# A change to a kernel

A Trainium2 kernel in raw Bass. Each change is traced through the code before it is run; then its result is given, and at the end why.

## The inputs

From the reference program:

~~~python
D_MODEL = 1024
BATCH = 1
SEQ = 128
DEPTH = 2
DEC_BATCH = 1
DEC_SEQ = 512
PAST_LEN = 128
GRID_W = 64
N_BRANCH = 3
BRANCH_W = D_MODEL // 2
HY_ORDER = 2
HY_WIDTH = BRANCH_W
HY_POS_BANDS = 16
HY_POS_DIM = 1 + 2 * HY_POS_BANDS
HY_FILT_HIDDEN = 64
HY_DECAY_TARGET = 1e-2
HY_FAST_DECAY = 0.3
HY_SLOW_DECAY = 1.5
NA_HEADS = 8
NA_HEAD_DIM = BRANCH_W // NA_HEADS
NA_WIN_ROWS = 8
NA_WIN_COLS = 16
DA_HEADS = 8
DA_HEAD_DIM = BRANCH_W // (2 * DA_HEADS)
DA_V_DIM = 2 * DA_HEAD_DIM
D_FF = -(-(8 * D_MODEL) // (3 * 256)) * 256
IN_W = 3 * HY_WIDTH + 3 * BRANCH_W + 3 * BRANCH_W + N_BRANCH * D_MODEL
ROPE_BASE = 10000.0
EPS = 1e-6
Q_BLOCK = 128
NEG_INF = -1e30
kernel_name = 'hybrid_diffusion_trunk_step'
~~~

The reference program's inputs, by name, type and shape:

~~~text
x_prompt: float32 [1, 128, 1024]
x_sample: float32 [1, 512, 1024]
cache_na_k: float32 [1, 2, 128, 8, 64]
cache_na_v: float32 [1, 2, 128, 8, 64]
cache_da_k: float32 [1, 2, 128, 8, 64]
cache_da_v: float32 [1, 2, 128, 8, 64]
c: float32 [1, 1024]
c_ctx: float32 [1024]
w_ada: float32 [2, 1024, 6144]
b_ada: float32 [2, 6144]
norm_mix: float32 [2, 1024]
norm_ffn: float32 [2, 1024]
w_in: float32 [2, 1024, 7680]
hy_conv_w: float32 [2, 3, 1536]
hy_conv_b: float32 [2, 1536]
hy_filt_w1: float32 [2, 33, 64]
hy_filt_b1: float32 [2, 64]
hy_filt_w2: float32 [2, 64, 64]
hy_filt_b2: float32 [2, 64]
hy_filt_w3: float32 [2, 64, 2048]
hy_filt_freq: float32 [2, 64]
hy_bias: float32 [2, 2, 512]
na_rpb: float32 [2, 8, 15, 31]
da_lambda: float32 [2, 4, 32]
da_subln: float32 [2, 64]
w_lift: float32 [2, 3, 512, 1024]
w_out: float32 [2, 1024, 1024]
w_ffn_in: float32 [2, 1024, 5632]
w_ffn_out: float32 [2, 2816, 1024]
norm_final: float32 [1024]
~~~

## The kernel

This version passes the check below. Parts that the changes do not touch are left out, as marked.

~~~python
import math
from contextlib import ExitStack
import numpy as np
import concourse.bass as bass
from concourse import mybir
F32 = mybir.dt.float32
F32R = mybir.dt.float32r
BF16 = mybir.dt.bfloat16
ALU = mybir.AluOpType
ACT = mybir.ActivationFunctionType
AX = mybir.AxisListType.X
DEPTH = 2
D = 1024
KD = D // 128
# ... lines 15 to 17 left out
HALF = T // 2
NT = T // 128
BW = 512
KB = BW // 128
HEADS = 8
GW = 64
ROWS = L // GW
BLK = 16
DFF = 2816
KF = DFF // 128
KFH = KF // 2
FEAT = 33
HID = 64
# ... lines 31 to 35 left out
N_UHY, N_NA, N_DA, N_MERGE, N_OUT = 12, 12, 12, 36, 8
N_FIN, N_FOUT = 2 * KFH, KFH
S_UHY = 0
S_NA = S_UHY + N_UHY
# ... lines 40 to 43 left out
S_FFN = S_OUT + N_OUT
# ... lines 45 to 56 stand in the diff
P_BADA, P_NMIX, P_NFFN, P_CW, P_CB, P_HB, P_END = 0, 48, 56, 64, 100, 112, 120
# ... lines 58 to 61 left out
def build(nc, a):
    ctx = ExitStack()
    with ctx:
        def sem(name):
            return ctx.enter_context(nc.semaphore(name))
# ... lines 67 to 77 left out
        ident = keep("ident", [128, 128], F32)
        identb = keep("identb", [128, 128], BF16)
        ones = keep("ones", [128, 128], F32)
# ... lines 81 to 89 left out
        mraw = keep("mraw", [128, 2 * N_ADA], F32)
# ... lines 91 to 102 left out
        def at(name, kib, shape, dt=F32):
            size = int(np.prod(shape[1:])) * (2 if dt == BF16 else 4)
            off = base + int(round(kib * 1024))
            assert off % 4 == 0 and off + size <= nc.sbuf_usable_end, (name, off + size)
            return nc.alloc_sbuf_tensor_at(name, list(shape), dt, offset=off)
# ... lines 108 to 128 left out
        fw3 = at("fw3", 135.5, [128, 2, 2, BW])
# ... lines 130 to 143 stand in the diff
        zeo = at("zeo", 92, [128, KB, 2, L // 2])
        yhy_lo = at("yhy_lo", 40, [128, KB, T], F32R)
# ... lines 146 to 155 left out
        yna_lo = at("yna_lo", 60.5, [128, KB, T], F32R)
        nav = at("nav", 71, [128, NT, BW])
        nao = at("nao", 81, [128, NT, BW])
        ncv = at("ncv", 93, [128, BW])
        nckT = at("nckT", 95, [128, KB, 128])
        bexp = at("bexp", 111.5, [128, HEADS, 5, 128])
        NRPB = 7 * 31 + 48
        rpbr = at("rpbr", 131.5, [128, HEADS, NRPB])
# ... lines 164 to 167 left out
        yda_hi = at("yda_hi", 71, [128, KB, T], F32R)
        yda_lo = at("yda_lo", 81, [128, KB, T], F32R)
# ... lines 170 to 185 left out
        ahi = at("ahi", 57.5, [128, KFH, T], F32R)
        alo = at("alo", 86, [128, KFH, T], F32R)
        silu = [at(f"silu{i}", 114.5 + 2.5 * i, [128, T]) for i in range(2)]
        gact = [at(f"gact{i}", 119.5 + 2.5 * i, [128, T]) for i in range(2)]
        xo = at("xo", 57.5, [128, KD, T])
        PS = ctx.enter_context(nc.psum_tensor("PS", [128, 8, 512], F32))
        PSF = PS[:, :, :].rearrange("p b n -> p (b n)")
        conds = nc.dram_tensor("conds", [128, 2, D], F32, kind="Internal").ap()
        part = nc.dram_tensor("part", [4, 128, 2, T], F32, kind="Internal").ap()
        spectra = nc.dram_tensor("spectra", [DEPTH, 2, NT, 128, 3, BW], F32, kind="Internal").ap()
        def pair(p):
            return PS[:, 2 * p:2 * p + 2, 0:HALF]
        def halves(ap):
            return ap.rearrange("p (h n) -> p h n", h=2)
# ... lines 200 to 213 left out
        s_csig = sem("cond_sigmoid")
        s_cs = sem("cond_silu")
# ... lines 216 to 225 left out
        s_l1in = sem("filter_larger")
        s_l1 = sem("filter_l1")
        s_fold = sem("filter_folded")
        s_sp = sem("spectrum_sum")
# ... lines 230 to 238 stand in the diff
        s_ss = sem("square_sums")
# ... lines 240 to 246 left out
        s_uraw = sem("uhy_raw")
# ... lines 248 to 262 left out
        s_nve = sem("na_v_kept")
        s_ncache = sem("na_cache_in")
# ... lines 265 to 273 left out
        s_yna = sem("yna_done")
# ... lines 275 to 278 left out
        s_dve = sem("da_v_kept")
# ... lines 280 to 295 left out
        s_yda = sem("yda_done")
# ... lines 297 to 312 left out
        s_fi = sem("ffn_in_sum")
        s_silu = sem("ffn_silu")
        s_gact = sem("ffn_product")
        s_ahi = sem("ffn_hi")
        s_act = sem("ffn_act")
        s_f = sem("ffn_out_sum")
        s_xf = sem("x_ffn_added")
        s_xo = sem("y_normed")
        per = {s.num: n for n, sems in (
# ... lines 322 to 326 left out
            (22, (s_fi, s_silu, s_gact, s_ahi, s_act)), (32, (s_hgate, s_hsig, s_hlift, s_hlused)), (8, (s_lift, s_lused, s_gate, s_sig)), (32, (s_dcache,)),
# ... lines 328 to 334 stand in the diff
        def nth(lay, s, n):
            return lay * per[s.num] + n
# ... lines 337 to 344 left out
        def _(sp):
# ... lines 346 to 359 left out
            def ada_load(m):
                j = m % ADA_SLOTS[0]
                if m >= ADA_SLOTS[0]:
                    sp.wait_ge(ada_used[0], m - ADA_SLOTS[0] + 1)
                sp.dma_start(ada[0][j][:, :], a["w_ada"][0, m]).then_inc(ada_in[0][j], 16)
# ... lines 365 to 369 left out
            for n in range(3):
# ... lines 371 to 379 stand in the diff
            for k in (0, 4):
# ... lines 381 to 384 left out
                sp.dma_start(a["y"][:, k:k + 2, HALF:T], xo[:, k:k + 2, HALF:T]).then_inc(s_out, 16)
# ... lines 386 to 391 stand in the diff
                    pool.wait_ge(w_hi, n - HI_ON_ACT.start + 1)
# ... lines 393 to 405 left out
        def _(pe):
            def tiles_of(lay, idx, work, ready=None):
                n = lay * STRIPS + idx
                wh, wl = whi[n % 2], wlo[n % 3]
                pe.wait_ge(w_split, n + 1)
                for t, (kt, hi, lo, p, start, stop, done) in enumerate(work):
                    if ready is not None and ready(t) is not None:
                        pe.wait_ge(*ready(t))
                    out = pair(p)
                    for m, (w, mv) in enumerate(((wh, hi), (wh, lo), (wl, hi))):
                        for h in range(2):
                            ins = pe.matmul(out[:, h, :], w[:, kt, :], mv[:, h * HALF:(h + 1) * HALF],
                                            start=start and m == 0, stop=stop and m == 2)
                            if t == m == h == 0:
                                ins.then_inc(w_used, 1)
                    if done is not None:
                        ins.then_inc(done, 1)
# ... lines 423 to 458 left out
            def h_work(p, done):
                return [(k, hhi[:, k, :], hlo[:, k, :], p, k == 0, k == KD - 1,
                         done if k == KD - 1 else None) for k in range(KD)]
# ... lines 462 to 481 left out
# ... lines 482 to 488 stand in the diff
                w, src = (par[0:FEAT, F_W1:F_W2], feats[:, :]) if n == 0 else (par[0:HID, F_W2:F_VEC], farg[0:HID, :])
# ... lines 490 to 507 left out
            def filter_norm(lay, o):
                pe.wait_ge(s_l1in, 2 * lay + o + 1)
                for seg, tiles in enumerate(((0,), (1, 2, 3, 4))):
                    for c in range(KB):
                        col = 16 * lay + 8 * o + 4 * seg + c
                        for i in tiles:
                            ins = pe.matmul(PS[:, 7, col:col + 1], tabs[:, 0, i, c * 128:(c + 1) * 128],
                                            ones[:, 0:1], start=(i == tiles[0]), stop=(i == tiles[-1]))
                ins.then_inc(s_l1, 1)
# ... lines 517 to 556 left out
            filter_spectra(0, 1, 1)
            filter_spectra(1, 0, 0)
# ... lines 559 to 572 stand in the diff
                for n in range(2, N_UHY):
                    if n >= 4:
                        pe.wait_ge(s_uraw, nth(lay, s_uraw, n - 3))
                    tiles_of(lay, S_UHY + n, h_work((n + 3) % 4, s_u))
                pe.wait_ge(s_tab, nth(lay, s_tab, 16 * 7))
                for o in range(2):
                    for i in range(NT):
# ... lines 580 to 590 stand in the diff
                            ins = pe.transpose(PS[:, i, c * 128:(c + 1) * 128], src, ident[:, :])
# ... lines 592 to 622 left out
                for n in range(8):
# ... lines 624 to 627 left out
                    tiles_of(lay, S_NA + n, h_work((n + 3) % 4, s_nq))
# ... lines 629 to 640 stand in the diff
# ... lines 641 to 648 left out
                    for out, r in heads:
                        pe.matmul(out[:, cache] if qb else out[:, 0:128], naq[r, ch, qb * 128:qb * 128 + 128],
                                  nckT[r, ch, :] if qb else nak[r, ch, 0:C], start=True, stop=True).then_inc(s_ns, 1)
                def na_turn(n):
# ... lines 653 to 658 stand in the diff
                        ins = pe.transpose(PS[:, 4 + n % 2, i * 128:(i + 1) * 128],
                                           nap[n % 2][:, i * 128:(i + 1) * 128], ident[:, :])
# ... lines 661 to 684 left out
# ... lines 685 to 699 stand in the diff
                pe.wait_ge(s_dqe, nth(lay, s_dqe, 8))
# ... lines 701 to 707 stand in the diff
# ... lines 708 to 729 left out
                def da_scores(n):
# ... lines 731 to 733 left out
# ... lines 734 to 739 stand in the diff
# ... lines 740 to 758 left out
                def da_pv(n):
# ... lines 760 to 764 left out
                    for r, (i, v) in enumerate(vs):
# ... lines 766 to 771 stand in the diff
# ... lines 772 to 780 left out
                    for j in range(j0 + 2 * more // 3, j0 + more):
                        merge_step(j)
                for j in range(steps_before(40), 384):
# ... lines 784 to 793 stand in the diff
# ... lines 794 to 821 left out
                for f in range(2):
                    s0 = S_FFN + f * (N_FIN + N_FOUT)
                    if f == 0:
                        first_strips(lay, s0, (0, 1), (None, s_fi), 2 * lay + 1, None)
                    for j in range(1 - f, KFH):
                        c = f * KFH + j
                        if c >= 2:
                            pe.wait_ge(s_gact, nth(lay, s_gact, c - 1))
# ... lines 830 to 845 stand in the diff
                        if work:
                            tiles_of(lay, s1 + st, work, lambda t: (s_act, nth(
                                lay, s_act, f * KFH + st * KD + t + 1)) if st * KD + t < KFH else None)
                    if f:
                        work = [(lay * STRIPS + s1 + st, kt, ahi[:, k, :], alo[:, k, :])
# ... lines 851 to 856 left out
        def _(act):
# ... lines 858 to 885 left out
            def ada_load(s, n, lm):
                j = n % ADA_SLOTS[s]
                if n >= ADA_SLOTS[s]:
                    act.wait_ge(ada_used[s], n - ADA_SLOTS[s] + 1)
                act.dma_start(ada[s][j][:, :], a["w_ada"][lm]).then_inc(ada_in[s][j], 16)
# ... lines 891 to 904 left out
            def taps_abs(lay, o):
                u = 2 * lay + o
                act.wait_ge(s_hev, 10 * u + 10)
                if u:
                    act.wait_ge(s_l1, u)
                for d in range(2):
# ... lines 911 to 916 stand in the diff
                A(fbias[:, lay, :], vec[:, 0:2], ACT.Copy, scale=vec[:, 2:3])
            act.drain()
# ... lines 919 to 924 left out
# ... lines 925 to 930 stand in the diff
# ... lines 931 to 961 left out
            for u in range(2 * DEPTH):
                for n in range(12):
# ... lines 964 to 968 left out
# ... lines 969 to 988 stand in the diff
# ... lines 989 to 993 left out
            for lay in range(DEPTH):
# ... lines 995 to 1018 left out
                for o in range(2):
# ... lines 1020 to 1033 left out
                    for c in range(KB):
# ... lines 1035 to 1040 left out
                        if o == 1:
                            act.wait_ge(s_zn, nth(lay, s_zn, 4 * o + c + 1))
                            if c == 0:
                                act.wait_ge(s_z, nth(lay, s_z, 10))
# ... lines 1045 to 1057 stand in the diff
                        act.wait_ge(w_used, n)
                        A(whi[n % 2][:, :, :], wraw[n % 3][:, :, :], ACT.Copy).then_inc(w_hi, 1)
                for n in range(8):
                    strip_hi(lay * STRIPS + S_NA + n + 1)
# ... lines 1062 to 1070 stand in the diff
                    strip_hi(lay * STRIPS + S_NA + n + 1)
                act.wait_ge(s_nv, nth(lay, s_nv, 1))
                for i in range(NT):
                    A(nav[:, i, :], PS[:, i, :], ACT.Copy).then_inc(s_nve, 1)
                act.wait_ge(s_nve, nth(lay, s_nve, 1))
                act.dma_start(a["new_na_v"][lay], nav[:, 0, :]).then_inc(s_ko, 16)
                for n in range(40):
# ... lines 1078 to 1082 left out
                    src = PS[:, n % 4, 0:nk] if qb == 0 else nap[n % 2][:, 0:nk]
                    A(nap[n % 2][:, 0:nk], src, ACT.Exp, bias=mx[:, n % 2:n % 2 + 1], scale=-1.0,
                      accum_out=sums[:, 0, n:n + 1]).then_inc(s_np, 1)
# ... lines 1086 to 1097 stand in the diff
                    act.wait_ge(s_dq, nth(lay, s_dq, n + 1))
                    if n >= 2:
# ... lines 1100 to 1105 stand in the diff
                for i in range(NT):
                    A(dav[:, i, :], PS[:, i, :], ACT.Copy).then_inc(s_dve, 1)
                act.wait_ge(s_dve, nth(lay, s_dve, 1))
# ... lines 1109 to 1161 left out
# ... lines 1162 to 1168 stand in the diff
                    for m in range(2):
# ... lines 1170 to 1173 left out
                        A(halves(sig[m][:, :]), pair(2 + m), ACT.Sigmoid).then_inc(s_sig, 1)
# ... lines 1175 to 1183 left out
                act.dma_start(cond[2][:, :, :], conds).then_inc(s_cond[1], 16)
                for k in range(ADA_SLOTS[2]):
                    ada_load(2, LATE0[lay] + k, late[k])
                for f in range(2):
                    for j in range(KFH):
                        c = f * KFH + j
# ... lines 1190 to 1198 stand in the diff
                    if f == 0:
# ... lines 1200 to 1209 left out
        def _(dve):
            V = nc.vector
            def add_squares(nrm, i):
                k, cols = (i, slice(0, T)) if i < KD - 1 else (KD - 1, slice((i - 7) * HALF, (i - 6) * HALF))
                sq, ssum = (sq_later, ssum_later) if nrm else (sq_first, ssum_first)
                dve.wait_ge(s_sq, 9 * nrm + i + 1)
                dve.drain()
                if k == 1:
                    V.tensor_tensor(ssum[:, :], sq[0][:, :], sq[1][:, :], ALU.add).then_inc(s_ssa, 2)
                else:
                    V.tensor_tensor(ssum[:, cols], ssum[:, cols], sq[k % 2][:, cols], ALU.add).then_inc(s_ssa, 1)
            def norm_recip(nrm, h):
                dve.wait_ge(s_rt, 2 * nrm + h + 1)
                V.reciprocal(rcol[:, h, :], rcol[:, h, :])
# ... lines 1224 to 1230 stand in the diff
                if k == 0:
# ... lines 1232 to 1256 left out
            def ada_dot(s, n, m):
                j = n % ADA_SLOTS[s]
                dve.wait_ge(ada_in[s][j], 16 * (n // ADA_SLOTS[s] + 1))
                for c in range(2):
                    dve.drain()
                    ins = V.tensor_tensor_reduce(adap[s][:, :], ada[s][j][:, :], cond[s][:, c, :], 1.0, 0.0,
                                                 ALU.mult, ALU.add, mraw[:, 2 * m + c:2 * m + c + 1])
                ins.then_inc(ada_used[s], 1)
            def modulation(lay, m0, m1):
                dve.drain()
                V.tensor_tensor(mod[:, m0:m1, :], mraw[:, 2 * m0:2 * m1].rearrange("p (m s) -> p m s", s=2),
                                pars[:, lay, P_BADA + m0:P_BADA + m1].unsqueeze(2).broadcast_to([128, m1 - m0, 2]),
                                ALU.add)
                dve.drain()
# ... lines 1271 to 1305 left out
            def filter_fold(lay, o, half):
                u = 2 * lay + o
                if u:
                    dve.wait_ge(s_sp, 12 * (u - 1) + (12 if half else N_A))
                near, far = taps[:, o, half, 0:2, :], taps[:, o, half, 2:4, :]
                for i, op in ((0, ALU.subtract if half else ALU.add), (1, ALU.add if half else ALU.subtract)):
                    ins = V.tensor_tensor(fold4[:, 2 * half + i], near, far, op)
                ins.then_inc(s_fold, 1)
            def filter_larger(lay, o):
                dve.wait_ge(s_abs, 2 * lay + o + 1)
                V.tensor_tensor(tabs[:, 0], tabs[:, 0], tabs[:, 1], ALU.max).then_inc(s_l1in, 1)
            def filter_linv(lay):
                dve.wait_ge(s_l1, 2 * lay + 2)
                V.reciprocal(linvs[:, lay], PS[:, 7, 16 * lay:16 * lay + 16])
            def dots(m0, m1):
                for m in range(m0, m1):
                    ada_dot(0, m, m)
            for lay in range(DEPTH):
                V.memset(hid[lay][HID:128, :], 0.0)
            filter_arg(0, 0)
# ... lines 1326 to 1363 stand in the diff
            dve.drain()
            for lay in range(DEPTH):
# ... lines 1366 to 1386 left out
                for o in range(2):
# ... lines 1388 to 1399 left out
                    for c in range(KB):
# ... lines 1401 to 1419 left out
                        else:
                            dve.wait_ge(s_yhi, nth(lay, s_yhi, c + 1))
                            V.tensor_tensor(yhy_lo[:, c, 0:C], t[:, 0:C], yhy_hi[:, c, 0:C], ALU.subtract)
# ... lines 1423 to 1428 stand in the diff
                        off = 16 * d
                        src = rpbr[:, h, off:off + 7 * 31 + 16]
                        V.tensor_scalar(bexp[:, h, 1 + d, :].rearrange("p (r c) -> p r c", r=ROWS),
                                        grid_rows(src), -1.0, None, ALU.mult)
                dve.drain()
# ... lines 1434 to 1457 left out
                def na_out(qb):
                    dve.wait_ge(s_npv, nth(lay, s_npv, 8 * qb + 8))
                    V.reciprocal(rsum[:, 0, 8 * qb:8 * qb + 8], sums[:, 0, 8 * qb:8 * qb + 8])
                    dve.drain()
                    V.tensor_tensor(nao[:, qb, :].rearrange("p (h d) -> p h d", h=HEADS),
                                    PS[:, 6 + qb % 2, :].rearrange("p (h d) -> p h d", h=HEADS),
# ... lines 1464 to 1471 stand in the diff
# ... lines 1472 to 1480 left out
# ... lines 1481 to 1487 stand in the diff
                    V.tensor_tensor(lamt[:, 32 * d:32 * d + 32], lam4[:, 2 * d, :], lam4[:, 2 * d + 1, :], ALU.mult)
                dve.drain()
# ... lines 1490 to 1492 left out
                V.scalar_tensor_tensor(lamt[:, 68:69], lamt[:, 67:68], rep[:, R_LI:R_LI + 1], lamt[:, 66:67],
# ... lines 1494 to 1499 stand in the diff
                    V.tensor_copy(dst[:, n % 4, 0:C], r[:, 0:C])
                    V.tensor_tensor(dst[:, n % 4, C:T], r[:, C:T], ropec[:, :], ALU.mult)
                    dve.drain()
                    V.tensor_tensor(dsw[:, :], dsw[:, :], ropes[:, :], ALU.mult)
                    dve.drain()
# ... lines 1505 to 1511 left out
                def da_diff(n):
# ... lines 1513 to 1521 left out
                    V.scalar_tensor_tensor(p1[:, lo:640], p2[:, lo:640], c, p1[:, lo:640],
                                           ALU.mult, ALU.add).then_inc(s_da, 1)
                def da_out(n):
                    qb, h = n // HEADS, n % HEADS
# ... lines 1526 to 1531 stand in the diff
                    if r < 4:
                        return
                    m, cols = (r - 4) // 2, slice(r % 2 * HALF, (r % 2 + 1) * HALF)
                    dve.wait_ge(s_hlift, nth(lay, s_hlift, 4 * g + r - 3))
                    dve.wait_ge(s_hsig, nth(lay, s_hsig, 4 * g + r - 3))
                    lift = PS[:, 5 + e % 3, 0:HALF]
                    if g % 2 == 0:
                        if g:
                            dve.wait_ge(s_spill, nth(lay, s_spill, 8 * g))
                        V.tensor_tensor(hacc[:, m, cols], hsig[m][:, cols], lift, ALU.mult).then_inc(s_hlused, 1)
                    else:
                        V.tensor_tensor(hsig[m][:, cols], hsig[m][:, cols], lift, ALU.mult)
                        dve.drain()
                        V.tensor_tensor(hacc[:, m, cols], hacc[:, m, cols], hsig[m][:, cols],
                                        ALU.add).then_inc(s_hlused, 1)
# ... lines 1547 to 1567 left out
                dve.drain()
# ... lines 1569 to 1583 stand in the diff
# ... lines 1584 to 1595 left out
                def add_to_x(m, p, gate, done, hs=(0, 1)):
                    for h in hs:
                        for sgm, cols in SEGMENTS[h]:
                            ins = V.scalar_tensor_tensor(
                                x[:, m, cols], PS[:, 2 * p + h, cols.start - h * HALF:cols.stop - h * HALF],
                                mod[:, gate + m, sgm:sgm + 1], x[:, m, cols], ALU.mult, ALU.add)
                    ins.then_inc(done, 1)
# ... lines 1603 to 1630 left out
                for f in range(2):
                    for j in range(KFH):
# ... lines 1633 to 1642 stand in the diff
                                late_dot()
# ... lines 1644 to 1650 stand in the diff
# ... lines 1651 to 1659 left out
            for h in range(2):
# ... lines 1661 to 1663 left out
                cols = slice(h * HALF, (h + 1) * HALF)
                for k in range(KD):
                    V.scalar_tensor_tensor(xo[:, k, cols], x[:, k, cols], nfin[:, k:k + 1], pair(2)[:, h, 0:HALF],
                                           ALU.mult, ALU.mult).then_inc(s_xo, 1)
# ... lines 1668 to 1673 stand in the diff
# ... lines 1674 to 1752 left out
        c0 = np.clip(cq - BLK // 2, 0, GW - BLK)
# ... lines 1754 to 1773 left out
    def cols(w, c0, k=KD):
# ... lines 1775 to 1851 left out
~~~

## The check

Each version is built for the chip and then run in the instruction-level simulator with its race detector on. The run must end, and the outputs must be finite and agree with the reference within bounds. A version can fail by a data race, a semaphore race, a deadlock, NaN or inf, wrong values, a read of memory that it has not written, or a refusal by the build. The simulator fills memory that was never written with NaN and refuses most reads of bytes that still belong to an earlier tile. The race detector takes semaphore waits and drains, with what follows from them, as order. Queue order serves between TensorE's matmuls and transposes, except in the row-tile case below; on another engine it does not order a compute instruction's write after an earlier compute instruction's read, whatever the distance. It also counts as data races, when nothing orders them, two engines on one PSUM bank and 32-partition quadrant, reads included; two matmuls from different row tiles of one tiling mode into one bank and quadrant; and two Pool instructions in which different Q7 cores both read or both write the same 16 partitions, the cores being counted from each operand's start partition. A wait on an engine's compute instruction covers its earlier compute instructions. Most reads of SBUF or PSUM bytes last written under another tensor's name are refused, padding included.

## Change 1, to the kernel above

~~~diff
--- before.py
+++ after.py
@@ -45,12 +45,14 @@
 STRIPS = S_FFN + 2 * (N_FIN + N_FOUT)
 N_ADA = 6 * KD
 N_ADA1, N_ADA2 = 3 * KD, 5 * KD
-ADA_SLOTS = (2, 3, 4)
+ADA_SLOTS = (2, 3, 4, 2)
+POOL_M = range(KD, 2 * KD)
 LATE = [[(0, m) for m in range(N_ADA2, N_ADA)] + [(1, m) for m in range(N_ADA2)],
         [(1, m) for m in range(N_ADA2, N_ADA)]]
 LATE0 = [0, len(LATE[0])]
-HI_ON_ACT = range(S_NA + 1, S_NA + N_NA)
+HI_ON_ACT = range(S_NA + 4, S_NA + N_NA)
 NA_BLOCKS = [[0, 1], [0, 1, 2], [1, 2, 3], [2, 3]]
+NA_TURNED = (4, 5, 0, 1, 2)
 NA_BIAS0 = [2, 1, 1, 0]
 MASK0 = [0, 2, 5, 8]
 DA_MAP = 896
@@ -130,14 +132,16 @@
         wsum = at("wsum", 143.5, [128, 2, BW])
         fpar = at("fpar", 147.5, [128, FP_END])
         ada = [[at(f"ada{s}{i}", k + d * i, [128, D]) for i in range(ADA_SLOTS[s])]
-               for s, (k, d) in enumerate(((127, 20.5), (140, 4), (136.5, 4)))]
-        cond = [at(f"cond{s}", k, [128, 2, D]) for s, k in enumerate((92, 81, 124.5))]
-        adap = [at(f"adap{s}", k, [128, D]) for s, k in enumerate((123, 97, 132.5))]
+               for s, (k, d) in enumerate(((127, 20.5), (140, 4), (136.5, 4), (136.5, 11)))]
+        cond = [at(f"cond{s}", k, [128, 2, D]) for s, k in enumerate((92, 81, 124.5, 111.5))]
+        adap = [at(f"adap{s}", k, [128, D]) for s, k in enumerate((123, 97, 132.5, 143.5))]
+        pada, pprod = at("pada", 32, [128, D]), at("pprod", 36, [128, D])
         csig = at("csig", 40, [128, 2, D])
         sq_first = [at(f"sqf{i}", 135.5 + 2.5 * i, [128, T]) for i in range(2)]
         ssum_first = at("ssumf", 140.5, [128, T])
         sq_later = [at(f"sq{i}", 40 + 2.5 * i, [128, T]) for i in range(2)]
         rdiag = [at(f"rdiag{i}", 55 + 1.5 * i, [128, 3, 128]) for i in range(1)] * 2
+        rdiag_first = at("rdiagf", 153.5, [128, 3, 128])
         tn = [at(f"tn{i}", 47.5 + 2.5 * i, [128, T]) for i in range(3)]
         ssum_later = at("ssum", 47.5, [128, T])
         uhy = at("uhy", 40, [128, 12, TW])
@@ -230,9 +234,12 @@
         s_spev = sem("spectrum_kept")
         s_spout = [sem(f"spectrum_out{i}") for i in range(N_HST)]
         s_tab = sem("tables_in")
-        ada_in = [[sem(f"ada_in{s}{i}") for i in range(ADA_SLOTS[s])] for s in range(3)]
-        ada_used = [sem(f"ada{s}_used") for s in range(3)]
-        s_cond = [sem("cond1_in"), sem("cond2_in")]
+        ada_in = [[sem(f"ada_in{s}{i}") for i in range(ADA_SLOTS[s])] for s in range(4)]
+        ada_used = [sem(f"ada{s}_used") for s in range(4)]
+        s_pin = sem("pool_chunk_in")
+        s_pprod = sem("pool_chunk_product")
+        s_psum = sem("pool_chunk_sum")
+        s_cond = [sem("cond1_in"), sem("cond2_in"), sem("cond3_in")]
         s_modr = sem("mod_ready")
         s_sq = sem("squares")
         s_ssa = sem("squares_added")
@@ -328,7 +335,7 @@
             (40, (s_ns, s_nm, s_np, s_nt, s_npt, s_npv, s_ds, s_dm, s_dp, s_da, s_dt, s_dpt, s_dpv, s_do)),
             (48, (s_ncache,)), (64, (s_ko,)), (80, s_hld), (112, (s_tab,)), (64, (s_spill, s_back))) for s in sems}
         def steps_before(n):
-            return min(5 * n, 40) + max(0, (312 * (min(n, 40) - 8)) // 32)
+            return 8 + min(4 * n, 32) + max(0, (312 * (min(n, 40) - 8)) // 32)
         def halves_in(steps):
             g, r = divmod(steps, 48)
             return 8 * g + (r // 8 if r < 32 else 4 + (r - 32) // 4)
@@ -371,9 +378,7 @@
                 strip_load(n)
             sp.wait_ge(s_wts, DEPTH)
             sp.wait_ge(s_fsin, 2 * DEPTH)
-            for m in range(ADA_SLOTS[0]):
-                ada_load(m)
-            for m in range(ADA_SLOTS[0], N_ADA1):
+            for m in range(KD):
                 ada_load(m)
             for n in range(3, DEPTH * STRIPS):
                 strip_load(n)
@@ -386,6 +391,12 @@
             sp.wait_ge(s_out, 16 * 6)
         @block.gpsimd
         def _(pool):
+            pool.wait_ge(s_cs, 1)
+            for k in range(len(POOL_M)):
+                pool.wait_ge(s_pin, 16 * (k + 1))
+                nc.gpsimd.tensor_tensor(pprod[:, :], pada[:, :], cond[0][:, 0, :], ALU.mult)
+                pool.drain()
+                nc.gpsimd.tensor_tensor(pada[:, :], pada[:, :], cond[0][:, 1, :], ALU.mult).then_inc(s_pprod, 1)
             for n in range(DEPTH * STRIPS):
                 raw, hi, lo = (w[:, :, :].rearrange("p k n -> p (k n)") for w in (wraw[n % 3], whi[n % 2], wlo[n % 3]))
                 if n in HI_ON_ACT:
@@ -482,7 +493,7 @@
             def norm_spread(nrm, h):
                 pe.wait_ge(s_rd, 2 * nrm + h + 1)
                 for b, c0 in enumerate(BLOCKS):
-                    ins = pe.matmul(pair(2)[:, h, c0:c0 + 128], ones[:, :], rdiag[h][:, b, :], start=True, stop=True)
+                    ins = pe.matmul(pair(2)[:, h, c0:c0 + 128], ones[:, :], (rdiag[h] if nrm else rdiag_first)[:, b, :], start=True, stop=True)
                 ins.then_inc(s_rs, 1)
             def mlp(lay, n, p):
                 par = fpar[:, F_LAY * lay:F_LAY * lay + F_LAY]
@@ -559,14 +570,14 @@
             filter_taps(1, 1)
             filter_norm(0, 1)
             filter_spectra(1, 0, 1)
+            filter_spectra(1, 1, 0)
             filter_norm(1, 0)
-            filter_spectra(1, 1, 0)
             for h in range(2):
                 norm_sums(0, h)
-            filter_norm(1, 1)
+            filter_spectra(1, 1, 1)
             for h in range(2):
                 norm_spread(0, h)
-            filter_spectra(1, 1, 1)
+            filter_norm(1, 1)
             pe.wait_ge(s_const, 16 * 8)
             for lay in range(DEPTH):
                 first_strips(lay, S_UHY, (3, 0), (s_u, s_u), 2 * lay, (s_spev, 24 * DEPTH) if lay == 0 else None)
@@ -580,11 +591,13 @@
                         if i == 0:
                             if o == 0:
                                 pe.wait_ge(s_uconv, nth(lay, s_uconv, 4))
-                                pe.wait_ge(s_uraw, nth(lay, s_uraw, 12))
+                                pe.wait_ge(s_uraw, nth(lay, s_uraw, 10))
                             else:
                                 pe.wait_ge(s_zn, nth(lay, s_zn, 4))
                         else:
                             pe.wait_ge(s_zeo, nth(lay, s_zeo, 4 * o + 4))
+                            if o == 0 and i % 2 == 0:
+                                pe.wait_ge(s_uraw, nth(lay, s_uraw, 10 + i // 2))
                         for c in range(KB):
                             src = uhy[:, c, 0:128] if i == 0 else \
                                 zeo[:, c, (i - 1) // 2, (i - 1) % 2 * 128:(i - 1) % 2 * 128 + 128]
@@ -629,12 +642,13 @@
                 pe.wait_ge(s_nqe, nth(lay, s_nqe, 8))
                 v_strips(lay, S_NA + 8, s_nv)
                 pe.wait_ge(s_ncache, nth(lay, s_ncache, 48))
-                pe.wait_ge(s_nve, nth(lay, s_nve, 5))
                 def na_scores(u):
                     qb, ch = u // 4, u % 4
                     heads = [(PS[:, (2 * u + i) % 4, :], slice(64 * i, 64 * i + 64)) for i in range(2)]
                     if u >= 2:
                         pe.wait_ge(s_np, nth(lay, s_np, 2 * u - 2))
+                    else:
+                        pe.wait_ge(s_nve, nth(lay, s_nve, 2 * u + 2))
                     if qb:
                         j = qb - 1
                         b0, nb = NA_BLOCKS[j][0], len(NA_BLOCKS[j])
@@ -653,6 +667,8 @@
                     qb = n // HEADS
                     nk = 1 if qb == 0 else len(NA_BLOCKS[qb - 1]) + 1
                     pe.wait_ge(s_np, nth(lay, s_np, n + 1))
+                    if n == 0:
+                        pe.wait_ge(s_nve, nth(lay, s_nve, 5))
                     if n >= 2:
                         pe.wait_ge(s_npt, nth(lay, s_npt, n - 1))
                     for i in range(nk):
@@ -685,15 +701,13 @@
                 pe.wait_ge(s_npt, nth(lay, s_npt, 40))
                 for qb in range(NT):
                     pe.wait_ge(s_no, nth(lay, s_no, qb + 1))
-                    if qb >= 2:
-                        pe.wait_ge(s_yna, nth(lay, s_yna, qb - 1))
                     for c in range(KB):
-                        ins = pe.transpose(PS[:, 4 + qb % 2, c * 128:(c + 1) * 128],
+                        ins = pe.transpose(PS[:, NA_TURNED[qb], c * 128:(c + 1) * 128],
                                            nao[:, qb, c * 128:(c + 1) * 128], ident[:, :])
                     ins.then_inc(s_noT, 1)
                 for n in range(8):
-                    if n == 3:
-                        pe.wait_ge(s_yna, nth(lay, s_yna, 5))
+                    if 1 <= n < 4:
+                        pe.wait_ge(s_yna, nth(lay, s_yna, min(n + 3, 5)))
                     if n >= 4:
                         pe.wait_ge(s_dqe, nth(lay, s_dqe, n - 3))
                     tiles_of(lay, S_DA + n, h_work((n + 3) % 4, s_dq))
@@ -701,7 +715,6 @@
                 v_strips(lay, S_DA + 8, s_dv)
                 pe.wait_ge(s_dcache, nth(lay, s_dcache, 32))
                 pe.wait_ge(s_drope, nth(lay, s_drope, 8))
-                pe.wait_ge(s_dve, nth(lay, s_dve, 5))
                 ys = ((yhy_hi, yhy_lo), (yna_hi, yna_lo), (yda_hi, yda_lo))
                 def merge_step(j):
                     g, r = divmod(j, 48)
@@ -734,6 +747,8 @@
                     q1, q2 = (daq[r, ch, qb * 128:qb * 128 + 128] for r in (r1, r2))
                     if n >= 1:
                         pe.wait_ge(s_dp, nth(lay, s_dp, n))
+                    else:
+                        pe.wait_ge(s_dve, nth(lay, s_dve, 5))
                     if qb == 0:
                         pe.matmul(PS[:, 1, 0:128], q1, dak[r1, ch, 0:C], start=True, stop=True)
                         pe.matmul(PS[:, 2, 384:512], q2, dak[r2, ch, 0:C], start=True, stop=True).then_inc(s_ds, 1)
@@ -766,6 +781,8 @@
                         ins = pe.matmul(PS[:, 4, 128:192], dpt[:, i, :], v,
                                         start=(r == 0), stop=(r == len(vs) - 1))
                     ins.then_inc(s_dpv, 1)
+                for j in range(steps_before(0)):
+                    merge_step(j)
                 for n in range(41):
                     j0, more = steps_before(n), steps_before(n + 1) - steps_before(n)
                     if n < 40:
@@ -784,10 +801,10 @@
                     merge_step(j)
                 pe.wait_ge(s_don, nth(lay, s_don, 1))
                 for qb in range(NT):
-                    if qb >= 2:
-                        pe.wait_ge(s_yda, nth(lay, s_yda, qb - 1))
+                    if qb == 4:
+                        pe.wait_ge(s_yda, nth(lay, s_yda, 1))
                     for c in range(KB):
-                        ins = pe.transpose(PS[:, qb % 2, c * 128:(c + 1) * 128],
+                        ins = pe.transpose(PS[:, qb % 4, c * 128:(c + 1) * 128],
                                            dao[:, qb, c * 128:(c + 1) * 128], ident[:, :])
                     ins.then_inc(s_doT, 1)
                 pe.wait_ge(s_hsig, nth(lay, s_hsig, 32))
@@ -830,16 +847,18 @@
                         if f and j < 2:
                             pe.wait_ge(s_xf, nth(lay, s_xf, 6 + 2 * j))
                         for u in range(2):
-                            tiles_of(lay, s0 + 2 * j + u, h_work(2 * (j % 2) + u, s_fi if u else None))
+                            tiles_of(lay, s0 + 2 * j + u, h_work(2 * (c % 2) + u, s_fi if u else None))
                     s1 = s0 + N_FIN
-                    pe.wait_ge(s_gact, nth(lay, s_gact, (f + 1) * KFH))
+                    pe.wait_ge(s_gact, nth(lay, s_gact, (f + 1) * KFH - 1))
                     mine = [(st, kt) + divmod(st * KD + kt, KFH) for st in range(N_FOUT) for kt in range(KD)]
                     for st in range(N_FOUT):
                         work = []
                         for _, kt, m, k in mine[st * KD:st * KD + KD]:
                             if f == 0 or m < KD - 1:
-                                work.append((kt, ahi[:, k, :], alo[:, k, :], m % 4, k == 0, k == KFH - 1,
-                                             s_f if k == KFH - 1 else None))
+                                work.append((kt, ahi[:, k, :], alo[:, k, :], (m + 2 - 2 * f) % 4, k == 0,
+                                             k == KFH - 1, s_f if k == KFH - 1 else None))
+                        if st == 1:
+                            pe.wait_ge(s_gact, nth(lay, s_gact, (f + 1) * KFH))
                         for m in range(4, KD):
                             if (m * KFH) // KD == st:
                                 pe.wait_ge(s_xf, nth(lay, s_xf, f * 8 + m - 3))
@@ -911,6 +930,17 @@
                     A(tabs[:, d, 0, :], ctaps[:, o, d, :], ACT.Abs)
                     ins = A(tabs[:, d, 1:NT, :], taps[:, o, d, :, :], ACT.Abs)
                 ins.then_inc(s_abs, 1)
+            def pool_load(k):
+                act.dma_start(pada[:, :], a["w_ada"][0, POOL_M[k]]).then_inc(s_pin, 16)
+            def pool_sum(k):
+                m = POOL_M[k]
+                act.wait_ge(s_pprod, k + 1)
+                for c, t in enumerate((pprod, pada)):
+                    ins = A(t[:, :], t[:, :], ACT.Copy, accum_out=mraw[:, 2 * m + c:2 * m + c + 1])
+                ins.then_inc(s_psum, 1)
+                if k + 1 < len(POOL_M):
+                    act.wait_ge(s_psum, k + 1)
+                    pool_load(k + 1)
             act.wait_ge(s_fpar, 16)
             for lay in range(DEPTH):
                 vec = fpar[:, F_LAY * lay + F_VEC:F_LAY * lay + F_VEC + 3]
@@ -925,6 +955,7 @@
             A(csig[:, :, :], cond[0][:, :, :], ACT.Sigmoid).then_inc(s_csig, 1)
             act.wait_ge(s_cs, 1)
             act.dma_start(conds, cond[0][:, :, :]).then_inc(s_csd, 16)
+            pool_load(0)
             act.wait_ge(s_hmm, 20)
             act.dma_start(fw3[:, :, :, :], a["fw3"][1]).then_inc(s_fw3[1], 16)
             act.wait_ge(s_wcol, 16)
@@ -969,20 +1000,19 @@
                     elif u == 0 and n == 11:
                         mlp_sin(1, 1)
                         taps_abs(0, 0)
-                    elif u == 1 and n == N_A - 1:
-                        taps_abs(0, 1)
-                    elif u == 2 and n == N_A - 1:
-                        taps_abs(1, 0)
-                    elif u == 3 and n == 2:
-                        taps_abs(1, 1)
-                    if u == 3 and 3 <= n < N_A:
-                        if n == 3:
+                    elif u in (1, 2) and n == 11:
+                        taps_abs(u // 2, u % 2)
+                    if (u, n) in POOL_AT:
+                        pool_sum(POOL_AT.index((u, n)))
+                    if u == 3 and n < 5:
+                        if n == 0:
                             act.wait_ge(s_hmm, 40)
-                        for i in range(2 * n - 6 + (n > 3), 2 * n - 3):
+                        for i in range(2 * n - (n > 0), 2 * n + 1):
                             norm_square(0, i, (s_xin, 16))
                     if u == 3 and n == N_A - 1:
                         norm_root(0, 0)
                         norm_root(0, 1)
+                        taps_abs(1, 1)
             act.wait_ge(s_modr, 1)
             for i in range(2 * KD):
                 norm_high(0, i)
@@ -1045,13 +1075,13 @@
                             A(yhy_hi[:, c, 0:C], ztmp[c % 2][:, 0:C], ACT.Copy)
                             A(blocks_of(yhy_hi[:, c, C:T]), grid(ztmp[c % 2][:, LAT0:LAT0 + L]), ACT.Copy).then_inc(s_yhi, 1)
                 act.wait_ge(s_yhy, nth(lay, s_yhy, 4))
-                act.dma_start(nckT[:, :, :], a["cache_na_k"][lay]).then_inc(s_ncache, 16)
-                act.dma_start(ncv[:, :], a["cache_na_v"][lay]).then_inc(s_ncache, 16)
-                act.dma_start(rpbr[:, :, :], a["rpb"][lay]).then_inc(s_ncache, 16)
                 if lay == 0:
                     act.dma_start(cond[1][:, :, :], conds).then_inc(s_cond[0], 16)
                     for k in range(ADA_SLOTS[1]):
                         ada_load(1, k, (lay, N_ADA1 + k))
+                act.dma_start(rpbr[:, :, :], a["rpb"][lay]).then_inc(s_ncache, 16)
+                act.dma_start(nckT[:, :, :], a["cache_na_k"][lay]).then_inc(s_ncache, 16)
+                act.dma_start(ncv[:, :], a["cache_na_v"][lay]).then_inc(s_ncache, 16)
                 def strip_hi(n):
                     if n in HI_ON_ACT:
                         act.wait_ge(w_in[n % 3], 16 * (n // 3 + 1))
@@ -1062,9 +1092,11 @@
                     act.wait_ge(s_nq, nth(lay, s_nq, n + 1))
                     dst, sc = (naq, -0.125) if n < 4 else (nak, 1.0)
                     A(halves(dst[:, n % 4, :]), pair((n + 3) % 4), ACT.Copy, scale=sc).then_inc(s_nqe, 1)
-                    for k in range(max(2 * n, 3), 2 * n + 2):
+                    for k in range(max(2 * n - 1, 3), 2 * n + 1):
                         if lay == 0:
                             ada_load(1, k, (lay, N_ADA1 + k))
+                if lay == 0:
+                    ada_load(1, 15, (lay, N_ADA1 + 15))
                 act.wait_ge(s_nqe, nth(lay, s_nqe, 8))
                 act.dma_start(a["new_na_k"][lay], nak[:, :, 0:C]).then_inc(s_ko, 16)
                 for n in range(8, N_NA):
@@ -1086,12 +1118,16 @@
                 act.wait_ge(s_ko, nth(lay, s_ko, 16 * 2))
                 for qb in range(NT):
                     act.wait_ge(s_noT, nth(lay, s_noT, qb + 1))
-                    src = PS[:, 4 + qb % 2, :]
+                    src = PS[:, NA_TURNED[qb], :]
                     A(yna_hi[:, :, qb * 128:(qb + 1) * 128], src.rearrange("p (c n) -> p c n", c=KB),
                       ACT.Copy).then_inc(s_nyhi, 1)
                 act.wait_ge(s_yna, nth(lay, s_yna, 5))
                 act.dma_start(dckb[:, :, :], a["cache_da_k"][lay]).then_inc(s_dcache, 16)
                 act.dma_start(dcv[:, :], a["cache_da_v"][lay]).then_inc(s_dcache, 16)
+                if lay == 0:
+                    act.dma_start(cond[3][:, :, :], conds).then_inc(s_cond[2], 16)
+                    for k in range(ADA_SLOTS[3]):
+                        ada_load(3, k, (lay, 2 * KD + k))
                 act.wait_ge(s_lamv, nth(lay, s_lamv, 1))
                 A(lamt[:, 66:68], lamt[:, 64:66], ACT.Exp).then_inc(s_lame, 1)
                 for n in range(8):
@@ -1100,6 +1136,8 @@
                         act.wait_ge(s_drope, nth(lay, s_drope, n - 1))
                     A(halves(draw[n % 2][:, :]), pair((n + 3) % 4), ACT.Copy,
                       scale=-DA_SCALE if n < 4 else 1.0).then_inc(s_dqe, 1)
+                    if lay == 0 and 1 <= n < KD - 1:
+                        ada_load(3, n + 1, (lay, 2 * KD + n + 1))
                 act.wait_ge(s_drope, nth(lay, s_drope, 8))
                 act.dma_start(a["new_da_k"][lay], dak[:, :, 0:C]).then_inc(s_ko, 16)
                 act.wait_ge(s_dv, nth(lay, s_dv, 1))
@@ -1162,7 +1200,7 @@
                 act.wait_ge(s_ko, nth(lay, s_ko, 16 * 4))
                 for qb in range(NT):
                     act.wait_ge(s_doT, nth(lay, s_doT, qb + 1))
-                    A(yda_hi[:, :, qb * 128:(qb + 1) * 128], PS[:, qb % 2, :].rearrange("p (c n) -> p c n", c=KB),
+                    A(yda_hi[:, :, qb * 128:(qb + 1) * 128], PS[:, qb % 4, :].rearrange("p (c n) -> p c n", c=KB),
                       ACT.Copy).then_inc(s_dyhi, 1)
                 early_out(3)
                 for i in range(4):
@@ -1190,9 +1228,9 @@
                         act.wait_ge(s_fi, nth(lay, s_fi, c + 1))
                         if c >= 2:
                             act.wait_ge(s_gact, nth(lay, s_gact, c - 1))
-                        A(halves(silu[j % 2][:, :]), pair(2 * (j % 2)), ACT.Silu).then_inc(s_silu, 1)
+                        A(halves(silu[c % 2][:, :]), pair(2 * (c % 2)), ACT.Silu).then_inc(s_silu, 1)
                         act.wait_ge(s_gact, nth(lay, s_gact, c + 1))
-                        A(ahi[:, j, :], gact[j % 2][:, :], ACT.Copy).then_inc(s_ahi, 1)
+                        A(ahi[:, j, :], gact[c % 2][:, :], ACT.Copy).then_inc(s_ahi, 1)
                         for k in range(2 * c + 8, 2 * c + 10) if f else range(c + 3, c + 4):
                             if c and k < len(late):
                                 ada_load(2, LATE0[lay] + k, late[k])
@@ -1224,7 +1262,7 @@
                 dve.drain()
                 if h:
                     dve.wait_ge(s_rs, 2 * nrm + h)
-                V.tensor_tensor(rdiag[h][:, :, :], ident[:, :].unsqueeze(1).broadcast_to([128, 3, 128]),
+                V.tensor_tensor((rdiag[h] if nrm else rdiag_first)[:, :, :], ident[:, :].unsqueeze(1).broadcast_to([128, 3, 128]),
                                 rcol[:, h, :].unsqueeze(2).broadcast_to([128, 3, 128]), ALU.mult).then_inc(s_rd, 1)
             def norm_scaled(nrm, i):
                 k, h = i % KD, i // KD
@@ -1326,38 +1364,42 @@
             dve.wait_ge(s_fpar, 16)
             filter_weights(0)
             filter_arg(0, 1)
-            dve.wait_ge(s_csig, 1)
-            V.tensor_tensor(cond[0][:, :, :], cond[0][:, :, :], csig[:, :, :], ALU.mult).then_inc(s_cs, 1)
             dve.wait_ge(s_decay, 16)
             filter_keep(0, 0)
             filter_fold(0, 0, 0)
             filter_keep(0, 1)
             filter_fold(0, 0, 1)
+            dve.wait_ge(s_csig, 1)
+            V.tensor_tensor(cond[0][:, :, :], cond[0][:, :, :], csig[:, :, :], ALU.mult).then_inc(s_cs, 1)
             filter_arg(1, 0)
             filter_fold(0, 1, 0)
             filter_arg(1, 1)
             filter_weights(1)
+            filter_fold(0, 1, 1)
             filter_larger(0, 0)
-            filter_fold(0, 1, 1)
-            dots(0, 3)
             filter_keep(1, 0)
+            filter_fold(1, 0, 0)
+            dots(0, 2)
             filter_larger(0, 1)
-            filter_fold(1, 0, 0)
-            dots(3, 9)
+            filter_fold(1, 0, 1)
             filter_keep(1, 1)
-            filter_fold(1, 0, 1)
+            filter_fold(1, 1, 0)
+            dots(2, 4)
+            filter_fold(1, 1, 1)
+            add_squares(0, 1)
+            for k in range(2, 5):
+                add_squares(0, k)
             filter_larger(1, 0)
-            filter_fold(1, 1, 0)
-            dots(9, 12)
-            filter_larger(1, 1)
-            filter_fold(1, 1, 1)
-            for k in range(1, KD + 1):
+            for k in range(5, KD + 1):
                 add_squares(0, k)
             dve.wait_ge(s_const, 16 * 8)
             for h in range(2):
                 norm_recip(0, h)
-            dots(12, N_ADA1)
-            modulation(0, 0, N_ADA1)
+            dots(4, 6)
+            filter_larger(1, 1)
+            dots(6, KD)
+            dve.wait_ge(s_psum, len(POOL_M))
+            modulation(0, 0, 2 * KD)
             norm_scale(0, 0)
             for lay in range(DEPTH):
                 filter_linv(lay)
@@ -1423,6 +1465,10 @@
                             V.tensor_tensor(blocks_of(yhy_lo[:, c, C:T]), grid(t[:, LAT0:LAT0 + L]),
                                             blocks_of(yhy_hi[:, c, C:T]), ALU.subtract).then_inc(s_yhy, 1)
                 V.memset(bexp[:, :, 0:5:4, :], 0.0)
+                if lay == 0:
+                    dve.wait_ge(s_cond[0], 16)
+                    for k in range(3):
+                        ada_dot(1, k, N_ADA1 + k)
                 dve.wait_ge(s_ncache, nth(lay, s_ncache, 48))
                 for d in range(3):
                     for h in range(HEADS):
@@ -1464,8 +1510,7 @@
                                     rsum[:, 0, 8 * qb:8 * qb + 8].unsqueeze(2).broadcast_to([128, HEADS, 64]),
                                     ALU.mult).then_inc(s_no, 1)
                 if lay == 0:
-                    dve.wait_ge(s_cond[0], 16)
-                    for k in range(N_ADA2 - N_ADA1):
+                    for k in range(3, N_ADA2 - N_ADA1):
                         ada_dot(1, k, N_ADA1 + k)
                     modulation(lay, N_ADA1, N_ADA2)
                     norm_scale(lay, 1)
@@ -1481,7 +1526,7 @@
                 for qb in range(NT):
                     dve.wait_ge(s_nyhi, nth(lay, s_nyhi, qb + 1))
                     cols = slice(qb * 128, (qb + 1) * 128)
-                    V.tensor_tensor(yna_lo[:, :, cols], PS[:, 4 + qb % 2, :].rearrange("p (c n) -> p c n", c=KB),
+                    V.tensor_tensor(yna_lo[:, :, cols], PS[:, NA_TURNED[qb], :].rearrange("p (c n) -> p c n", c=KB),
                                     yna_hi[:, :, cols], ALU.subtract).then_inc(s_yna, 1)
                 lam4 = rep[:, R_LAM:R_LAM + 128].rearrange("p (a d) -> p a d", a=4)
                 for d in range(2):
@@ -1494,6 +1539,10 @@
                                        ALU.subtract, ALU.subtract)
                 for n in range(8):
                     dst, r = (daq, daq, daq, daq, dak, dak, dak, dak)[n], draw[n % 2]
+                    if lay == 0:
+                        if n == 0:
+                            dve.wait_ge(s_cond[2], 16)
+                        ada_dot(3, n, 2 * KD + n)
                     dve.wait_ge(s_dqe, nth(lay, s_dqe, n + 1))
                     dve.drain()
                     V.stream_shuffle(dsw[:, :], r[:, C:T], [i ^ 1 for i in range(32)])
@@ -1526,6 +1575,8 @@
                     dve.wait_ge(s_dpv, nth(lay, s_dpv, n + 1))
                     V.tensor_scalar(dao[:, qb, 64 * h:64 * h + 64], PS[:, 4, 128:192],
                                     rsum2[:, 2 * n:2 * n + 1], None, ALU.mult).then_inc(s_do, 1)
+                if lay == 0:
+                    modulation(lay, 2 * KD, N_ADA1)
                 dve.drain()
                 def early_merge(e):
                     g, r = divmod(e, 8)
@@ -1569,15 +1620,17 @@
                 o3 = dao[:, :, :].rearrange("p t (h d) -> p (t h) d", h=HEADS)
                 V.tensor_tensor(o3, o3, ssq[:, :].unsqueeze(2).broadcast_to([128, 40, 64]), ALU.mult)
                 dve.drain()
+                for e in range(kept, 61):
+                    early_merge(e)
                 V.tensor_tensor(o3, o3, lamt[:, 0:64].unsqueeze(1).broadcast_to([128, 40, 64]),
                                 ALU.mult).then_inc(s_don, 1)
-                for e in range(kept, 64):
+                for e in range(61, 64):
                     early_merge(e)
                 dve.wait_ge(s_ko, nth(lay, s_ko, 16 * 4))
                 for qb in range(NT):
                     dve.wait_ge(s_dyhi, nth(lay, s_dyhi, qb + 1))
                     cols = slice(qb * 128, (qb + 1) * 128)
-                    V.tensor_tensor(yda_lo[:, :, cols], PS[:, qb % 2, :].rearrange("p (c n) -> p c n", c=KB),
+                    V.tensor_tensor(yda_lo[:, :, cols], PS[:, qb % 4, :].rearrange("p (c n) -> p c n", c=KB),
                                     yda_hi[:, :, cols], ALU.subtract).then_inc(s_yda, 1)
                 for i in range(4):
                     for m in range(2):
@@ -1633,10 +1686,10 @@
                         c = f * KFH + j
                         dve.drain()
                         dve.wait_ge(s_silu, nth(lay, s_silu, c + 1))
-                        V.tensor_tensor(halves(gact[j % 2][:, :]), halves(silu[j % 2][:, :]), pair(2 * (j % 2) + 1),
+                        V.tensor_tensor(halves(gact[c % 2][:, :]), halves(silu[c % 2][:, :]), pair(2 * (c % 2) + 1),
                                         ALU.mult).then_inc(s_gact, 1)
                         dve.wait_ge(s_ahi, nth(lay, s_ahi, c + 1))
-                        V.tensor_tensor(alo[:, j, :], gact[j % 2][:, :], ahi[:, j, :],
+                        V.tensor_tensor(alo[:, j, :], gact[c % 2][:, :], ahi[:, j, :],
                                         ALU.subtract).then_inc(s_act, 1)
                         for _ in range(1 + f):
                             if done < len(late):
@@ -1644,7 +1697,7 @@
                                 done += 1
                     for m in range(KD - f):
                         dve.wait_ge(s_f, nth(lay, s_f, f * 8 + m + 1))
-                        add_to_x(m, m % 4, 40, s_xf)
+                        add_to_x(m, (m + 2 - 2 * f) % 4, 40, s_xf)
                         if f == 0:
                             for _ in range(2):
                                 if done < len(late):
@@ -1668,6 +1721,7 @@
 SPECTRA = (("A", 0), ("alt", 0), ("A", 1), ("alt", 1), ("A", 2), ("A", 3), ("A", 4),
            ("B", 0), ("B", 1), ("B", 2), ("B", 3), ("B", 4))
 N_A = 7
+POOL_AT = ((0, 11), (1, 3), (1, 6), (1, 10), (2, 3), (2, 6), (2, 10), (3, 5))
 N_HST = 6
 Z_BANK, CTX_BANK = (6, 4), 5
 BLOCKS = (0, 128, 192)
~~~

### Trace

1. Hunks, in the order of the diff.
 - Constants: a fourth `ADA_SLOTS` entry, `POOL_M` = 8..15, `HI_ON_ACT` from 16, `NA_TURNED` = (4,5,0,1,2).
 - Buffers: `ada3` at 136.5 and 147.5, `cond3` at 111.5, `adap3` at 143.5, `pada` at 32, `pprod` at 36, `rdiag_first` at 153.5.
 - Semaphores: `s_pin`, `s_pprod`, `s_psum`, `s_cond[2]`, `ada_in[3]`, `ada_used[3]`.
 - `steps_before` starts at 8. SP loads 8 chunks, Pool multiplies 8.
 - PE: `rdiag_first` in the spread; `filter_norm` and `filter_spectra` reordered; `s_uraw`, `s_nve`, `s_dve` waits moved; NA turns use banks 4,5,0,1,2; DA turns use `qb % 4`; FFN pairs go by `c`.
 - ACT: `pool_load`/`pool_sum`, later `taps_abs`, `ada3` loads, reordered cache DMAs, matching banks.
 - DVE: filter order changed, gate dots moved into the DA loop, early merges before `s_don`, FFN by `c`.

2. Pool chunks. ACT loads `pada` (s_pin 16), Pool writes `pprod`, drains, multiplies `pada` in place, s_pprod 1. `pool_sum(0)` waits 1, sums both into `mraw` 16 and 17, s_psum 1; ACT waits 1 before the DMA of chunk 1. Chunk 7 is loaded after s_psum 7 at (2,10) and summed at (3,5). Pool waits s_pin for each k, which follows the sum that read `pprod`. Operands are SBUF, legal for Pool. DVE waits `s_psum` 8 before `modulation`. What else lies at 32 to 40 KiB is in left-out lines. The handshake closes.

3. Later s_cs. ACT waits `s_cs` before `act.wait_ge(s_hmm, 20)`. DVE now does `filter_keep(0,0)` and `(0,1)` first. Does either need ACT work behind that wait? The old ACT already waited for 20 tap products of one bank each, more than 8 banks hold, so keeping must already proceed without later ACT work. No cycle is seen.

4. `ada3`. ACT loads 0 and 1, then n+1 = 2..7 at n = 1..6, waiting `ada_used[3]` ≥ n. DVE does dot n before waiting dqe n+1, so dot n-1 is reached in time. Slots wait 16*(n//2+1): 16,16,32,...,64. Loads follow `s_yna` 5, behind the `ada1` dots on DVE. `modulation(lay, 16, 24)` follows all eight. Good.

5. `HI_ON_ACT` = 16..23. ACT calls `strip_hi` with 13..20 and 21..24; the excluded ones do nothing. w_hi reaches 8; Pool waits n-15 = 1..8. Closed.

6. NA banks. Scores u=0 use banks 0,1 with s_nve 2; u=1 uses 2,3 with s_nve 4; turn 0 on bank 4 waits 5. Final turns use 4,5,0,1,2 after s_npt 40, hence after s_np 40. The DA strips: n=1 takes banks 0,1 after s_yna 4; n=2 takes 2,3 after 5; n=3 takes 4,5 after 5. Closed.

7. Merge and DA turns. `steps_before(0)` = 8, (8) = 40, (40) = (41) = 352, as before at the end. DA turns use banks 0..3, and bank 0 again after s_yda 1. Merges up to 60 before `s_don`: e=60 waits s_hlift 29, and PE issues all 384 steps before it waits `s_don`; lift e=63 reuses the bank of e=60, which is merged. The users of `halves_in` are left out.

8. FFN. f=0: c=10 uses pairs 0,1, c=9 pairs 2,3, freed at s_gact 10. Out m=0 takes pair 2, m=1 pair 3, m=2 (strip 2) pair 0 after s_gact 11. f=1, c=11 takes pairs 2,3 after s_xf 6, which covers m=4,5; c=12 takes 0,1 after 8. f=1 out: m=0 pair 0, last c=21 pairs 2,3. Closed.

9. Filter order for deadlock. `filter_fold(1,0,0)` waits s_sp 19, `(1,0,1)` 24, `(1,1,0)` 31, `(1,1,1)` 36. PE issues spectra (1,0,0), then taps (1,1), norm (0,1) (l1in 2, sent before keep(1,1)), spectra (1,0,1), (1,1,0), norm (1,0). l1in 3 needs s_abs 3 at ACT (2,11) and squares 1..4 by (3,2), both fed by products already issued. Squares run to 8 at (3,4), then sums, roots at (3,6), then `taps_abs(1,1)`. It moves forward.

10. Bank 7. `filter_norm` writes `PS[:, 7, col:col + 1]`, with col 24..31 for (1,1). DVE reads `PS[:, 7, 16 * lay:16 * lay + 16]` in `filter_linv(lay)` after `dve.wait_ge(s_l1, 2 * lay + 2)`, so lay 0 waits only for 2. Is norm (1,1), which brings s_l1 to 4, ordered with that read?
 Before: PE ran `filter_norm(1, 1)`, then `norm_spread(0, h)`. DVE's `norm_recip(0, 1)` waits `s_rs` 1, an increment behind norm (1,1), so the read was ordered.
 After: PE runs spread 0, spread 1, then `filter_norm(1, 1)`. s_rs 1 no longer covers it.

11. The DVE path after `norm_recip`: `dots(4, 6)`, `filter_larger(1, 1)` (waits s_abs 4, sends l1in 4), `dots(6, KD)` (waits on `ada_in`, fed by SP), `s_psum` 8 (ACT at (3,5)), `modulation(0, 0, 16)`, `norm_scale(0, 0)`, `filter_linv(0)` with s_l1 ≥ 2, satisfied since norm (0,1). None of the visible waits comes from PE's norm (1,1). In the other direction PE waits only l1in 4, sent before the read. Thus PE writes bank 7, all four quadrants, while DVE may read bank 7. The columns differ (24..31 against 0..15), but the Trainium skill's PSUM page says a different address in the same bank and quadrant still collides, and the check counts it. `filter_linv(1)` waits 4, too late for lay 0. The body of `norm_scale` is left out; its printed role is DVE arithmetic on `mod`.

12. Weighing. Handshakes, banks and counts elsewhere close. The unordered bank 7 pair exists on every schedule for a detector that goes by waits, and comes before the layer work. The forecast is a data race between `filter_norm(1, 1)` on PE and `filter_linv(0)` on DVE.

Verdict before the run: it fails with a data race (chance of passing: 8 in 100).

### Result

The version failed with a data race.

~~~text
PsumBankConflict: PSUM bank conflict (core 0): DVE READ(PS) and the earlier PE WRITE(PS) both use PSUM bank 7, partitions 0-31, and nothing orders them: the earlier instruction is PE instruction #236 and engine DVE is only synchronized with PE instructions through #213.
Prior Instruction I-2663 :  PE Matmult out=[dt.float32@PS_set+3615:[[4096, 128], [1, 1]]] in=[dt.float32@ones_60_set:[[128, 128], [1, 1]], dt.float32@tabs_84_set+2432:[[5120, 128], [1, 128]]] start_tensor_calc=False stop_tensor_calc=True tile_size=(128, 128) tile_position=(0, 0)  update:S[filter_l1]++1
Current Instruction I-22909 : DVE Reciprocal wait:S[filter_l1]>=2 out=[dt.float32@linvs_71_set:[[32, 128], [1, 16]]] in=[dt.float32@PS_set+3584:[[4096, 128], [1, 16]]] 
~~~

## Trying a fix

Steps 10 and 11 found it. The write at `PS_set+3615` is bank 7, column 31, the last matmul of `filter_norm(1, 1)`; the Reciprocal at `PS_set+3584` is `filter_linv(0)`, whose wait is only 2. DVE must wait for `s_l1` 4, and before `modulation`, where `s_rs` used to cover this norm for all later work too.

~~~diff
--- before.py
+++ after.py
@@ -1400,4 +1400,5 @@
             dots(6, KD)
             dve.wait_ge(s_psum, len(POOL_M))
+            dve.wait_ge(s_l1, 2 * DEPTH)
             modulation(0, 0, 2 * KD)
             norm_scale(0, 0)
~~~

The fourth `s_l1` increment sits on the last matmul of `filter_norm(1, 1)`, so the wait orders all its bank 7 writes and `tabs` reads before both reciprocals. PE needs only `s_rd` and `s_l1in` 4 to get there, both sent earlier by DVE, and `taps_abs(1, 1)` needs no later DVE work, so no cycle appears. The remaining risk is a second fault that this early stop hid, in the moved loads, banks or left-out lines. Chance of passing: 77 in 100.

The patched version passed the check.

The run confirms that the pair in bank 7 is ordered and that no cycle arises in the simulator; the patched version was not run on a chip. The patch cures the fault. The wait sits earlier than bank 7 needs: `modulation(0, 0, 2 * KD)` and `norm_scale(0, 0)` no longer overlap `filter_norm(1, 1)`. The wait in `filter_linv` is another place to mend. PE does not need "only" two signals: `norm_sums` and `filter_spectra(1, 1, 1)` also stand ahead of the norm in its queue, and their waits are in left-out lines, so that no cycle appears rests on the run.

## Why change 1 failed

The deciding rule in the check is that two engines may not be on one bank and quadrant when nothing orders them, even in disjoint columns; on the Trainium skill's PSUM page, that they may not be there at once. Before the change, PE's queue order protected the weak wait in `filter_linv(0)`: the spread that DVE waited for stood behind the norm.

That page reports collision errors and wrong reads on a chip. A chip is therefore exposed if the two overlap in time; whether they would was not run.

The trace in hindsight. Steps 10 and 11 decided it, and the message bears them out.

Step 3 inferred progress past `s_hmm` from product counts in left-out code. Step 2 left the neighbours at 32 to 40 KiB open, step 7 the users of `halves_in`, and step 11 the body of `norm_scale`. The message confirms that nothing in that last one orders the pair. The patched version passing the check settles the others for the simulator only. The trace named no second fault, and the run showed none.

To carry over. When a PE block that writes a PSUM bank is moved later, find every other engine's access to that bank in the quadrants written, other columns included. For an access meant to come after the block, check that its own wait or an earlier one on its engine still covers the block's last write; for one meant to come before, check that the block still waits for it.
